# A change to a kernel

A Trainium2 kernel in Tile. Each change is traced through the code before it is run; then its result is given, and at the end why.

## The inputs

From the reference program:

~~~python
D_MODEL = 1024
BATCH = 1
SEQ = 1024
DEPTH = 2
GRID_W = 64
CTX_LEN = 256
CHUNK = 128
WINDOW = 128
HEAD_DIM = 64
N_GROUPS = 4
GROUP_WIDTH = D_MODEL // N_GROUPS
MIX_WIDTH = N_GROUPS * GROUP_WIDTH
N_HEADS = GROUP_WIDTH // HEAD_DIM
N_KV_HEADS = N_HEADS // 2
KV_WIDTH = N_KV_HEADS * HEAD_DIM
IN_SPLITS = (2 * GROUP_WIDTH, GROUP_WIDTH,
             GROUP_WIDTH, GROUP_WIDTH, GROUP_WIDTH, GROUP_WIDTH,
             GROUP_WIDTH, KV_WIDTH, KV_WIDTH, GROUP_WIDTH,
             GROUP_WIDTH, KV_WIDTH, KV_WIDTH, GROUP_WIDTH)
IN_WIDTH = 11 * GROUP_WIDTH + 4 * KV_WIDTH
ROPE_BASE = 10000.0
RMS_EPS = 1e-6
ATTN_SCALE = HEAD_DIM ** -0.5
NEG_INF = -1e30
kernel_name = 'hybrid_parallel_group_flow_block'
_drawn_inputs = setup_inputs
def setup_inputs(seed: int = 0) -> dict:
    key = jax.random.key(seed)
    ks = jax.random.split(key, 20)
    f32 = jnp.float32
    nrm = lambda k, shape, s: jax.random.normal(k, shape, f32) * s
    base_rate = jnp.asarray(np.log(-np.log(1.0 - 2.0 ** (-5.0 - np.arange(N_HEADS)))), f32)
    return {
        'x': nrm(ks[0], (BATCH, SEQ, D_MODEL), 1.0),
        'c': nrm(ks[1], (BATCH, D_MODEL), 1.0),
        'ctx': nrm(ks[2], (BATCH, CTX_LEN, D_MODEL), 1.0),
        'c_ctx': nrm(ks[3], (D_MODEL,), 1.0),
        'norm_gain': 1.0 + nrm(ks[4], (DEPTH, D_MODEL), 0.02),
        'w_mod': nrm(ks[5], (DEPTH, D_MODEL, 3 * D_MODEL), 0.5 * D_MODEL ** -0.5),
        'b_mod': nrm(ks[6], (DEPTH, 3 * D_MODEL), 0.01),
        'w_in': nrm(ks[7], (DEPTH, D_MODEL, IN_WIDTH), D_MODEL ** -0.5),
        'w_out': nrm(ks[8], (DEPTH, MIX_WIDTH, D_MODEL), MIX_WIDTH ** -0.5),
        'mlp_mix': nrm(ks[9], (DEPTH, N_HEADS, CHUNK, CHUNK), CHUNK ** -0.5),
        'mlp_bias': 1.0 + nrm(ks[10], (DEPTH, N_HEADS, CHUNK), 0.1),
        'ret_decay_fwd': base_rate + nrm(ks[11], (DEPTH, N_HEADS), 0.05),
        'ret_decay_bwd': base_rate + nrm(ks[12], (DEPTH, N_HEADS), 0.05),
        'ret_norm': 1.0 + nrm(ks[13], (DEPTH, N_HEADS, HEAD_DIM), 0.02),
        'attn_q_norm': 1.0 + nrm(ks[14], (DEPTH, HEAD_DIM), 0.02),
        'attn_k_norm': 1.0 + nrm(ks[15], (DEPTH, HEAD_DIM), 0.02),
        'swa_q_norm': 1.0 + nrm(ks[16], (DEPTH, HEAD_DIM), 0.02),
        'swa_k_norm': 1.0 + nrm(ks[17], (DEPTH, HEAD_DIM), 0.02),
        'swa_sink': nrm(ks[18], (DEPTH, N_HEADS), 0.5),
    }
def setup_inputs(seed=0):
    import zlib
    import numpy as np
    out = dict(_drawn_inputs(seed))
    spreads = {}
    factors = {'norm_gain': 8.0,
     'b_mod': 5.959,
     'mlp_bias': 5.8,
     'ret_norm': 52.703,
     'attn_q_norm': 8.0,
     'attn_k_norm': 8.0,
     'swa_q_norm': 8.0,
     'swa_k_norm': 8.0,
     'swa_sink': 8.0}
    for name, (base, spread) in spreads.items():
        noise = np.random.default_rng([zlib.crc32(name.encode()), seed]).standard_normal(out[name].shape)
        drawn = base * np.exp(spread * noise) if base else spread * noise
        out[name] = jnp.asarray(drawn.astype(out[name].dtype))
    for name, factor in factors.items():
        out[name] = (out[name] * factor).astype(out[name].dtype)
    return out
~~~

## The kernel

This version passes the check below. Parts that the changes do not touch are left out, as marked.

~~~python
import heapq
from collections import deque
from contextlib import ExitStack
import numpy as np
import concourse.bacc as bacc
import concourse.bass as bass
import concourse.tile as tile
from concourse import mybir
from concourse.bass_utils import run_bass_kernel_spmd
F32 = mybir.dt.float32
F32R = mybir.dt.float32r
BF16 = mybir.dt.bfloat16
F16 = mybir.dt.float16
AF = mybir.ActivationFunctionType
ALU = mybir.AluOpType
AX = mybir.AxisListType
DEPTH = 2
# ... lines 18 to 24 stand in the diff
MASKS = [None, None, 0, None, 1]
PLAN = ("W0", "W1", "X0", "X1", "B1", "N1", "F1", "X2", "B0", "N0", "W2", "N2", "F0", "Z1", "Z2", "R0", "W3", "Z0", "M01", "B2", "S0",
        "M02", "X3", "W4", "M00", "F2", "N3", "R1", "B3", "P01", "F3", "R3", "Z3", "M11", "P02", "W5", "X4", "S1", "P00", "M10", "B4", "M12", "R2",
        "M03", "M13", "P11", "F4", "B5", "N4", "P03", "S2", "W6", "P12", "W7", "P10", "L", "F5", "Z4", "M20", "M22", "P13", "M04", "M21", "B6",
        "B7", "M24", "M23", "S3", "F6", "M14", "P21", "F7", "M32", "K", "P22", "M30", "M31", "M34", "P20", "P23", "P04", "P30", "P31", "P14", "P32",
        "M33", "P24", "P33", "P34")
GAP = 2
CHAIN = (1, 1, 1, 1)
PM = 6
TERMS = ((0, 0), (0, 1), (1, 0))
CHUNKS = ((0, 4), (4, 4), (8, 2))
P_SCALE = 16384.0
P_LOG = float(np.log(P_SCALE))
QK_SCALE = 4096.0
GELU_C = 0.7978845608028654
# ... lines 40 to 46 stand in the diff
    for p in range(2):
        a, b = r(128 * p, 128 * p + 128), r(64 * p, 64 * p + 64)
        cols[f"C{p}"] = np.concatenate([1792 + a, 2048 + b, 2176 + b])
        cols[f"D{p}"] = np.concatenate([2560 + a, 2816 + b, 2944 + b])
        cols[f"ua{p}"] = np.concatenate([a, 512 + a])
        cols[f"Bb{p}"] = np.concatenate([768 + a, 1536 + a])
    return cols
def _constants():
    f = np.float32
    p = np.arange(128)
    parts = {}
    parts["ident"] = np.eye(128, dtype=f)
    sel = np.zeros((128, 2), f)
    sel[[0, 32, 64, 96], 0] = 1.0
    sel[[1, 33, 65, 97], 1] = 1.0
    parts["sel"] = sel
    parts["colj"] = np.stack([127 - p, p], axis=1).astype(f)
    t = np.arange(1024)
    inv = (f(1.0) / (f(10000.0) ** (np.arange(0, 32, 2, dtype=f) / f(32)))).astype(f)
    ar = (t // 64).astype(f)[:, None] * inv[None, :]
    ac = (t % 64).astype(f)[:, None] * inv[None, :]
    ang = np.concatenate([ar, ar, ac, ac], axis=-1).astype(f)
    sign = np.where((np.arange(64) % 32) < 16, -1.0, 1.0)
    for name, a in (("cos", np.cos(ang.astype(np.float64))), ("sin", np.sin(ang.astype(np.float64)) * sign)):
        a = a.astype(f).reshape(8, 128, 64)
        parts[name] = np.concatenate([a[:, :, :32].transpose(1, 0, 2).reshape(128, 256), a[0, :, 32:]], axis=1)
    d = p[None, :] - p[:, None]
    parts["da"] = np.maximum(d, 0).astype(f)
    parts["db"] = np.maximum(-d, 0).astype(f)
    parts["rf"] = np.broadcast_to(p[None, :] + 1, (128, 128)).astype(f)
    parts["rb"] = np.broadcast_to(128 - p[None, :], (128, 128)).astype(f)
    mask = np.zeros((128, 5, 128), f)
    i, j = p[:, None], p[None, :]
    mask[:, 2] = np.where(j >= i, 0.0, -1e30)
    mask[:, 4] = np.where(j <= i, 0.0, -1e30)
    parts["mask"] = mask.reshape(128, 640)
    where, n = {}, 0
    for k, a in parts.items():
        where[k] = (n, n + a.shape[1])
        n += a.shape[1]
    return np.concatenate(list(parts.values()), axis=1).astype(f), where
def build(nc, tc, A, dbg=None):
    with ExitStack() as es, tc.manual_schedule():
        Program(nc, tc, A, es, dbg or {}).run()
class Program:
    def __init__(self, nc, tc, A, es, dbg):
        self.tc, self.A = tc, A
        self.V, self.S, self.G, self.T, self.SP = dbg.get("engines", (nc.vector, nc.scalar, nc.gpsimd, nc.tensor, nc.sync))
        pool = lambda n, **k: es.enter_context(tc.tile_pool(name=n, bufs=1, **k))
        self.cp, self.wp, self.gp = pool("const"), pool("w"), pool("gen")
        self.dp = pool("scratch", space=bass.MemoryType.DRAM)
        self.pp = pool("ps", space=bass.MemoryType.PSUM)
        self.uid = 0
        self.n = self.seq = self.next = 0
        self.due, self.jobs = [], deque()
        self.lc = [None] * DEPTH
        self.mods = [{} for _ in range(DEPTH)]
        self.ready = [-1] * NT
# ... lines 105 to 117 left out
    def tile(self, pool, shape, dt, tag, n, bufs=1):
        return pool.tile(list(shape), dt, tag=tag, name=self.nm(n), bufs=bufs)
    def ga(self, shape=(128, 512), dt=F32, n="ga"):
        return self.tile(self.gp, shape, dt, "ga", n, BUFS["ga"])
    def gv(self, shape=(128, 512), dt=F32, n="gv"):
        return self.tile(self.gp, shape, dt, "gv", n, BUFS["gv"])
    def gg(self, shape=(128, 512), dt=F32, n="gg"):
        return self.tile(self.gp, shape, dt, "gg", n, BUFS["gg"])
    def gd(self, shape=(128, 512), dt=F32, n="gd"):
        return self.tile(self.gp, shape, dt, "gd", n, BUFS["gd"])
    def sm(self, e, n="sm"):
        return self.tile(self.gp, (128, 8 if e == "g" else 16), F32, "sm" + e, n, BUFS["sm"])
    def pj(self, n="pj"):
        return self.tile(self.pp, (128, 512), F32, "pj", n, 2)
    def pm(self, n="pm", hold=1):
        for i in range(hold + 1):
            self.banks[self.n + i] = self.banks.get(self.n + i, 0) + 1
        return self.tile(self.pp, (128, 512), F32, "pm", n, PM)
    def later(self, d, fn):
        self.seq += 1
        heapq.heappush(self.due, (self.n + d, self.seq, fn))
# ... lines 139 to 145 left out
    def hook(self):
        self.n += 1
        while self.due and self.due[0][0] <= self.n:
            heapq.heappop(self.due)[2]()
        self.lows = [x for x in self.lows if x > self.n + CHAIN[0]]
        if self.jobs and self.n >= self.next and self.banks.get(self.n, 0) + 3 <= PM and len(self.lows) < 2:
            self.lows.append(self.n + sum(CHAIN))
            fn, gap = self.jobs.popleft()
            fn()
            self.next = max(self.next, self.n - 2) + gap
    def drain(self):
        while self.due or self.jobs:
            self.hook()
    def load_raw(self, g, q):
        if g < len(self.groups):
            r = self.raws[g, q] = self.tile(self.wp, (128, 512), F32, "raw", "raw", 4)
# ... lines 162 to 170 left out
    def next_group(self, mod=None):
# ... lines 172 to 175 left out
        if mod is not None:
            box = {}
            self.later(5, lambda: self.mod_load(mod, box))
            def products():
                self.mod_products(mod, box["raw"], box)
# ... lines 181 to 193 left out
    def unit_a(self, W, pair, last=False, layer=None, tiles=(0, 1)):
        ps = self.pj("ua")
        tail = self.tail() if last else {}
        steps = [(i, k) for k in range(KT) for i in tiles] if last else [(i, k) for i in tiles for k in range(KT)]
        for j, (i, k) in enumerate(steps):
            if j % 4 == 0:
                self.hook()
# ... lines 201 to 207 left out
    def unit_b(self, W, b, ch, last=False):
        t0, n = CHUNKS[ch]
        ps = self.pj("ub")
        tail = self.tail() if last else {}
        for k in range(KT):
            if k % (2 if n == 4 else 4) == 0:
                self.hook()
# ... lines 215 to 220 left out
    def constants(self):
# ... lines 222 to 243 left out
        self.HT = cp.tile([128, NT, KT, 2, 128], F32R, name="HT")
        dp = self.dp
        self.x1 = dp.tile([NL, 128, 1024], F32, name="x1")
        self.mxd = [dp.tile([NT, 128, KT, 128], F32, name=f"mxd{l}") for l in range(DEPTH)]
        self.gated = [dp.tile([2, 1024], F32, name=f"gate{l}") for l in range(DEPTH)]
        self.sgd = [dp.tile([2, 2, 128, NT * 128], F32, name=f"silu{l}") for l in range(DEPTH)]
        self.svd = [dp.tile([2, 128, NT * 128], F32, name=f"svt{l}") for l in range(DEPTH)]
    def more_constants(self):
        cw, c = self.cw, self.A["consts"]
        self.SP.dma_start(out=self.cst[:, self.first:], in_=c[:, self.first:self.small])
        for o, w in ((0, 512), (512, 128)):
            mf = self.gd(n="mf")
# ... lines 256 to 264 left out
    def mod_load(self, mod, box):
        l, n = mod
        box["raw"] = []
        for q in range(4):
            r = self.tile(self.wp, (128, 512), F32, "raw", "raw", 4)
            self.SP.dma_start(out=r.rearrange("p (a b) -> p a b", a=2), in_=self.A["wmod"][l, n][:, 2 * q:2 * q + 2, :])
            box["raw"].append(r)
        if n >= 8:
            o = 256 * (n - 8)
            box["gb"] = self.gd(n="gb")
            self.SP.dma_start(out=box["gb"][0:2, 0:256], in_=self.A["bmodgate"][l][:, o:o + 256])
    def mod_products(self, mod, raw, box):
        ps = box["ps"] = self.pm("mod")
        for h in range(2):
            for q in range(4):
                self.T.matmul(ps[32 * q:32 * q + 32, 0:256], self.cond[:, 2 * q + h, :], raw[q][:, 256 * h:256 * h + 256],
                              start=(h == 0), stop=(h == 1))
    def mod_evac(self, mod, box):
        box["ms"] = self.ga(n="ms")
        self.S.activation(box["ms"][:, 0:256], box["ps"][:, 0:256], AF.Copy)
    def mod_finish(self, mod, box):
# ... lines 286 to 288 left out
        if n < 8:
# ... lines 290 to 295 left out
            else:
                t = self.sm("v", "mt")
# ... lines 298 to 301 left out
        else:
            self.T.matmul(pc[0:2, 0:256], self.sel, ms[:, 0:256], start=True, stop=True)
            gb = box["gb"]
            box["go"] = self.gv(n="go")
# ... lines 306 to 311 left out
    def rstd(self, ss, n, inv):
        t, r = self.sm("g", "rt"), self.sm("g", "rr")
# ... lines 314 to 316 left out
    def evac(self, ps, n=512):
        o = self.ga(n="ev")
# ... lines 319 to 323 left out
    def norm_pair(self, l, pair, xr, steps, ss, x):
        V, S, G = self.V, self.S, self.G
        m, c = self.mods[l], (0 if pair < 4 else 1)
        st = self.sm("v", "nss")
        V.reduce_sum(st[:, 0:2], ss.rearrange("p (n i) -> p i n", i=2), axis=AX.X)
        r = self.rstd(st[:, 0:2], 2, 1.0 / 1024)
# ... lines 330 to 339 left out
        def shift(q, pt):
            k0 = 2 * q
            hf = self.ga(n="hf")
# ... lines 343 to 349 left out
            V.tensor_copy(hi, hv)
            self.e("hlow").tensor_sub(lo, hv, hi.bitcast(F32))
            if q == 3:
                self.ready[2 * pair] = self.ready[2 * pair + 1] = l
        for q in range(4):
            self.later(steps[0] + q * steps[3], lambda q=q: part(q))
    def layer_consts(self, l):
        A, V, S, SP, cp = self.A, self.V, self.S, self.SP, self.cp
        lc = self.lc[l] = {}
        t = lambda shape, n, tag=None: self.tile(cp, shape, F32, tag or n, n)
        mr = self.gd(n="mixr")
        SP.dma_start(out=mr.rearrange("p (h j) -> p h j", h=4), in_=A["mix"][l].rearrange("h i j -> i h j"))
        lt = t((128, 410), "lconst")
        SP.dma_start(out=lt[:, 0:406], in_=A["lconst"][l])
        gains = {"C": lt[:, 0:192], "D": lt[:, 192:384]}
        mb, rn, lg, lq, sk = (lt[:, i:j] for i, j in ((384, 388), (388, 390), (390, 398), (398, 402), (402, 410)))
        lc["gain"], lc["c"] = gains, {}
        lc["sink"], lc["nsink"], lc["mbias"], lc["rn"] = sk[:, 0:4], sk[:, 4:8], mb, rn
        self.later(3 if l else 1, lambda: self.layer_tables(l, gains, rn, lg, lq, sk, mr))
    def layer_tables(self, l, gains, rn, lg, lq, sk, mr):
        V, S, cp, lc = self.V, self.S, self.cp, self.lc[l]
        t = lambda shape, n, tag=None: self.tile(cp, shape, F32, tag or n, n)
        for typ in "CD":
            gn, mx = gains[typ], t((128, 8), f"gmx{typ}")
            g3 = gn.rearrange("p (h d) -> p h d", d=64)
            V.tensor_reduce(mx[:, 0:3], g3, axis=AX.X, op=ALU.max, apply_absolute_value=True)
            V.tensor_scalar(mx[:, 0:3], mx[:, 0:3], 1.0 / QK_SCALE, 1e-30, ALU.mult, ALU.max)
            V.reciprocal(mx[:, 3:6], mx[:, 0:3])
            V.tensor_mul(g3, g3, mx[:, 3:6].unsqueeze(2).to_broadcast([128, 3, 64]))
            V.tensor_scalar(mx[:, 6:7], mx[:, 1:2], mx[:, 2:3], 0.125, ALU.mult, ALU.mult)
            V.tensor_scalar(mx[:, 7:8], mx[:, 6:7], -1.0, None, ALU.mult)
            lc["c"][typ] = (mx[:, 6:7], mx[:, 7:8])
        V.tensor_scalar(sk[:, 4:8], sk[:, 0:4], -1.0, None, ALU.mult)
        V.tensor_scalar(rn, rn, 0.5, None, ALU.mult)
        mt = lc["mixT"] = t((128, 4, 128), "mixT")
        kd = t((128, 2, 4), "kd")
        S.activation(lg, lg, AF.Exp)
        S.activation(lq, lq, AF.Exp)
        V.tensor_scalar(lg, lg, -1.0, None, ALU.mult)
        V.tensor_scalar(lq, lq, -1.0, None, ALU.mult)
        cd = t((128, 4), "cd")
        S.activation(cd, lq, AF.Exp, scale=128.0)
        for fb in range(2):
            V.tensor_scalar(kd[:, fb, :], lg[:, 4 * fb:4 * fb + 4], self.colj[:, fb:fb + 1], None, ALU.mult)
        S.activation(kd, kd, AF.Exp)
        lc["kd"], lc["cd"], lc["lg"], lc["lq"] = kd, cd, lg, lq
        def mix():
            pt = self.pm("mixp")
            self.turn(pt, mr, 4, "mix")
            V.tensor_copy(mt.rearrange("p h j -> p (h j)"), pt)
        self.later(7, mix)
    def decay_tables(self, l):
        V, S, lc = self.V, self.S, self.lc[l]
        tab = self.gd(n="tab")
        self.SP.dma_start(out=tab, in_=self.A["consts"][:, self.cw["da"][0]:self.cw["da"][0] + 512])
        da, db, rf, rb = (tab[:, 128 * i:128 * i + 128] for i in range(4))
        dec = lc["dec"] = self.tile(self.gp, (128, 4, 128), F32, "vf", "dec", 1)
        qd = lc["qd"] = self.tile(self.ap, (128, 2, 2, 128), F32, "vh", "qd", 2)
        lg, lq = lc["lg"], lc["lq"]
        def products():
            for h in range(4):
                tb = self.gv(n="tb")
                V.tensor_scalar(tb[:, :128], db, lg[:, 4 + h:5 + h], None, ALU.mult)
                V.scalar_tensor_tensor(dec[:, h, :], da, lg[:, h:h + 1], tb[:, :128], ALU.mult, ALU.add)
            self.later(3, exps)
        def exps():
            S.activation(dec, dec, AF.Exp)
            for p in range(2):
                for fb in range(2):
                    S.activation(qd[:, p, fb, :], rf if fb == 0 else rb, AF.Exp, scale=lq[:, 2 * p + fb:2 * p + fb + 1])
        self.later(3, products)
    def nchunks(self):
        return 2 if self.last else 3
    def order(self):
        return (0, 1) if self.last else (2, 0, 1)
    def branches(self, l):
        self.l, self.last = l, l == DEPTH - 1
        st = {}
        for gi, g in enumerate(GROUPS):
            mod = None
            if l == 0 and 1 <= gi <= 12:
                mod = (0, 7 + gi) if gi < 5 else (1, gi - 5)
            elif l == 1 and 1 <= gi < 5:
                mod = (1, 7 + gi)
            start = l == 0 and gi == 0
            W = None if start else self.next_group(mod)
            if l == 1 and gi == 0:
                self.later(3, lambda: self.layer_consts(l))
            if l == 0 and gi == 4:
                self.later(8, lambda: self.mod_setup(1))
            p = int(g[-1]) if g[-1].isdigit() else 0
            if g[0] in "CD":
                self.qkv_group(W, g[0], p, start)
            elif g in ("gg", "sg"):
                self.gate_group(W, 0 if g == "gg" else 1)
            elif g == "v":
                self.v_group(W)
# ... lines 447 to 457 stand in the diff
        self.finish_branches()
    def qkv_group(self, W, typ, p, start=False):
        V, S, G = self.V, self.S, self.G
        l = self.l
        vf = self.tile(self.gp, (128, NT, 64), F32, "vf", "vf", 1)
        inv = self.tile(self.gp, (128, 1), F32, f"inv{typ}{p}", "inv", 1)
        qk, vh = None, None
        def context(ps):
            kvT = self.evac(ps, 256)
            self.when_bank(2, lambda: back(kvT))
        def back(kvT):
            pt = self.pm("kvx")
            self.turn(pt, kvT, 2, "kvx")
            self.later(1, lambda: first(4, pt, 1))
        def first(pair, ps, nh=3):
            w = 64 * nh
            raw = self.evac(ps, 2 * w + 128)[:, :2 * w + 128].rearrange("p (t c) -> p t c", t=2)
            sq = self.ga((128, 2, w), n="sq")
            S.activation(sq, raw[:, :, 0:w], AF.Square)
            S.activation(vf[:, 2 * pair:2 * pair + 2, :], raw[:, :, w:w + 64], AF.Copy)
            self.later(1, lambda: second(pair, raw, sq, nh))
        def second(pair, raw, sq, nh):
# ... lines 480 to 486 stand in the diff
            V.tensor_mul(qn.rearrange("p t (h d) -> p t h d", d=64), raw[:, :, 0:w].rearrange("p t (h d) -> p t h d", d=64),
                         r[:, 0:2 * nh].rearrange("p (t h) -> p t h", t=2).unsqueeze(3).to_broadcast([128, 2, nh, 64]))
# ... lines 489 to 495 stand in the diff
            for c, t in enumerate((a[:, 2 * pair:2 * pair + 2, :].unsqueeze(2), a[:, 8:9, :].unsqueeze(2))):
                E.tensor_mul(out[:, :, :, 32 * c:32 * c + 32], x[:, :, :, 32 * c:32 * c + 32], t.to_broadcast([128, 2, 3, 32]))
        def fourth(pair, qg):
            sw = self.ga((128, 12, 2, 16), n="sw")
            qv = qg.rearrange("p t (a b f) -> p (t a) b f", b=2, f=16)
            for b in range(2):
                S.activation(sw[:, :, b, :], qv[:, :, 1 - b, :], AF.Copy)
            qr = self.gv((128, 2, 192), n="qr")
            turned_by(V, qr.rearrange("p t (h d) -> p t h d", d=64), qg.rearrange("p t (h d) -> p t h d", d=64), self.cos, pair)
            self.later(1, lambda: fifth(pair, sw, qr))
        def fifth(pair, sw, qr):
            rt = self.gg((128, 2, 192), n="rt")
            turned_by(G, rt.rearrange("p t (h d) -> p t h d", d=64), sw.rearrange("p (t h a) b f -> p t h (a b f)", t=2, h=3), self.sin, pair)
            self.later(0, lambda: added(pair, qr, rt))
        def added(pair, qr, rt):
# ... lines 511 to 517 stand in the diff
            if nh == 3:
                S.activation(st[:, :, 0:2, 0:64], q4, AF.Copy)
            S.activation(kv(2), k4, AF.Copy)
            self.later(1, lambda: seventh(pair, st, q4, k4, kv))
        def seventh(pair, st, q4, k4, kv):
            nonlocal qk
            if qk is None:
                qk = self.tile(self.ap, (128, NT, 4, 128), F16, "qkt", "qkt", 2)
            if q4 is not None:
                self.e("qlow").tensor_sub(st[:, :, 0:2, 64:128], q4, st[:, :, 0:2, 0:64])
            self.e("klow").tensor_sub(kv(3), k4, kv(2))
            self.later(1, lambda: turned(pair, st, q4 is None))
        def turned(pair, st, keys):
            if keys:
                for t in range(2):
                    self.SP.dma_start_transpose(out=qk[:, 2 * pair + t, 2:4, :], in_=st[:, t, 2:4, :].rearrange("p b j -> p (b j)"))
            else:
                self.SP.dma_start_transpose(out=qk[:, 2 * pair:2 * pair + 2, :, :].rearrange("p t b j -> p (t b) j"),
                                            in_=st.rearrange("p t b j -> p (t b j)"))
        def largest():
            vm = self.sm("v", "vm")
            V.tensor_reduce(vm[:, 0:1], vf.rearrange("p t d -> p (t d)"), axis=AX.X, op=ALU.max, apply_absolute_value=True)
            self.when_bank(2, lambda: spread(vm))
        def spread(vm):
            pt = self.pm("vx", 2)
            self.T.matmul(pt[:, 0:128], vm[:, 0:1].to_broadcast([128, 128]), self.ident, start=True, stop=True)
            self.later(1, lambda: scales(pt))
        def scales(pt):
            vs = self.sm("v", "vs")
            V.reduce_max(vs[:, 2:3], pt[:, 0:128], axis=AX.X)
            V.tensor_scalar(vs[:, 0:1], vs[:, 2:3], 1.0 / P_SCALE, 1e-30, ALU.mult, ALU.max)
            V.reciprocal(vs[:, 1:2], vs[:, 0:1])
            V.tensor_scalar(inv, vs[:, 0:1], 0.5, None, ALU.mult)
            self.later(1, lambda: split(vs))
        def split(vs):
            nonlocal vh
            vh = self.tile(self.ap, (128, NT, 128), F16, "vh", "vh", 2)
            S.activation(vh[:, :, 0:64], vf, AF.Identity, scale=vs[:, 1:2], bias=self.zero)
            self.later(1, lambda: V.scalar_tensor_tensor(vh[:, :, 64:128], vf, vs[:, 1:2], vh[:, :, 0:64], ALU.mult, ALU.subtract))
        def queue():
            for ch in range(self.nchunks()):
                t0, n = CHUNKS[ch]
                box = {}
                for t in range(t0, t0 + n):
                    self.attend(typ, p, qk, lambda: vh, inv, t, t0, n, box)
        if start:
            self.start(first)
        pairs = () if start else (4, 0, 1, 2, 3) if self.last and (typ, p) != ("C", 0) else range(5)
        for pair in pairs:
            if self.last and pair == 4:
                context(self.unit_b(W, 1, 2, pair == pairs[-1]))
# ... lines 569 to 576 stand in the diff
            keys, masks = [8, 9], [None] * 2
        elif typ == "C":
            keys, masks = list(range(NT)), [None] * NT
        else:
            keys, masks = [8, 9, t], [None] * 3
            if t > 0:
                keys.insert(2, t - 1)
                masks.insert(2, 0)
            if t < NL - 1:
                keys.append(t + 1)
                masks.append(1)
        if len(keys) == NT:
            for h in range(2):
                self.jobs.append((lambda h=h: self.scores(typ, p, qk, vh, inv, t, t0, n, box, [h], keys, masks), GAP))
        else:
            self.jobs.append((lambda: self.scores(typ, p, qk, vh, inv, t, t0, n, box, [0, 1], keys, masks), GAP))
    def scores(self, typ, p, qk, vh, inv, t, t0, n, box, heads, keys, masks):
        V, S, G, T, SP = self.V, self.S, self.G, self.T, self.SP
        l, lc, nk = self.l, self.lc[self.l], len(keys)
        nh, ws, w = len(heads), 128 * nk, 128 * nk * len(heads)
        parts = [keys] * 2 if nh == 2 else [keys[:5], keys[5:]]
        sp = [self.pm("S", CHAIN[0]) for _ in range(0, w, 512)]
        for s in range(nh):
            i = 0
            while i < nk:
                o, m = s * nk + i, 1
                while i + m < nk and keys[i + m] == keys[i] + m and (o + m) % 4:
                    m += 1
                for b in (2, 3):
                    c = 128 * (o % 4)
                    T.matmul(sp[o // 4][:, c:c + 128 * m], qk[:, t, heads[s], :], qk[:, keys[i]:keys[i] + m, b, :], start=(b == 2), stop=(b == 3))
                i += m
        self.later(CHAIN[0], lambda: largest())
        def largest():
            cn = lc["c"][typ][1]
            mx = self.sm("v", "mx")
            P = self.tile(self.ap, (128, 1280), F32, "P", "P", 2)
            col = 4
            for s in range(nh):
                first, i = col, 0
                while i < nk:
                    o, m = s * nk + i, 1
                    mk = self.mask_of(masks, i, 1)
                    while i + m < nk and (o + m) % 4 and self.mask_of(masks, i, m + 1) is not None:
                        m += 1
                        mk = self.mask_of(masks, i, m)
                    c = 128 * (o % 4)
                    V.tensor_tensor_reduce(out=P[:, 128 * o:128 * (o + m)], in0=sp[o // 4][:, c:c + 128 * m], in1=mk,
                                           scale=1.0, scalar=-3e38, op0=ALU.add, op1=ALU.max, accum_out=mx[:, col:col + 1])
                    col += 1
                    i += m
                top = mx[:, first:first + 1]
                if col > first + 1:
# ... lines 630 to 633 left out
                else:
                    V.tensor_scalar(mx[:, s:s + 1], top, cn, lc["nsink"][:, 2 * p + heads[s]:2 * p + heads[s] + 1], ALU.mult, ALU.min)
            if typ == "D":
                V.tensor_scalar(mx[:, 0:nh], mx[:, 0:nh], P_LOG, None, ALU.add)
            self.later(CHAIN[1], lambda: exp(P, mx))
        def exp(P, mx):
            if "sum" not in box:
                box["sum"] = self.sm("s", "sum")
            for s, h in enumerate(heads):
                sv, col = box["sum"], 2 * (t - t0) + h
                S.activation(P[:, ws * s:ws * s + ws], P[:, ws * s:ws * s + ws], AF.Exp, scale=lc["c"][typ][0], bias=mx[:, s:s + 1], accum_out=sv[:, col:col + 1])
                if typ == "D":
                    S.activation(sv[:, 8 + col:9 + col], lc["sink"][:, 2 * p + h:2 * p + h + 1], AF.Exp, bias=mx[:, s:s + 1])
            self.later(CHAIN[2], lambda: high(P))
        def high(P):
            hls, o = [], 0
            for ks in parts:
                m = 128 * len(ks)
                HL = self.tile(self.ap, (128, 1280), F16, "HL", "HL", 4)
# ... lines 653 to 656 left out
        def low(P, hls):
            pt = self.tile(self.ap, (128, 2, 10, 128), F16, "PT", "PT", 3)
# ... lines 659 to 665 left out
        def values(pt):
            if vh() is None:
# ... lines 668 to 670 left out
            for i, ks in enumerate(parts):
                s = i if nh == 2 else 0
                for j, kt in enumerate(ks):
                    for pl in range(2):
                        m = 128 - 64 * pl
                        T.matmul(O[:, 128 * s:128 * s + m], pt[:, i, pl * len(ks) + j, :], vh()[:, kt, 0:m],
                                 start=(s == i and j == 0 and pl == 0),
                                 stop=(j == len(ks) - 1 and pl == 1 and (nh == 2 or i == 1)))
            self.later(1, lambda: out(O))
        def out(O):
            if "M" not in box:
                box["M"] = self.ga(n="M")
            M, c = box["M"], 128 * (t - t0) + 64 * heads[0]
            ov = O[:, :128 * nh].rearrange("p (h s d) -> p h s d", h=nh, s=2)
            mv = M[:, c:c + 64 * nh].rearrange("p (h d) -> p h d", h=nh)
            S.activation(mv, ov[:, :, 0, :], AF.Copy)
            self.later(0, lambda: add(M, mv, ov))
        def add(M, mv, ov):
            V.tensor_add(mv, mv, ov[:, :, 1, :])
            if t == t0 + n - 1 and heads[-1] == 1:
                gt = self.gd(n="gt")
                SP.dma_start(out=gt[:, :128 * n], in_=self.sgd[l][0 if typ == "C" else 1, p, :, 128 * t0:128 * (t0 + n)])
                sv, rs = box["sum"], self.sm("v", "rs")
# ... lines 694 to 705 left out
        def gate(pt, gt):
            m = self.gv(n="mg")
# ... lines 708 to 720 left out
    def silu2(self, ps, n, then):
        raw = self.evac(ps, n)
        th = self.ga(n="th")
        self.S.activation(th[:, :n], raw[:, :n], AF.Tanh, scale=0.5)
        def fin():
            o = self.gv(n="sl")
            self.V.scalar_tensor_tensor(o[:, :n], th[:, :n], 1.0, raw[:, :n], ALU.add, ALU.mult)
            then(o)
        self.later(2, fin)
    def gelu2(self, ps, n, then):
        raw = self.evac(ps, n)
        w = self.ga(n="gsq")
        self.S.activation(w[:, :n], raw[:, :n], AF.Square)
        def poly():
            self.e("gelu1").tensor_scalar(w[:, :n], w[:, :n], 0.044715, 1.0, ALU.mult, ALU.add)
            self.e("gelu2").tensor_mul(w[:, :n], w[:, :n], raw[:, :n])
            self.S.activation(w[:, :n], w[:, :n], AF.Tanh, scale=GELU_C)
            self.later(2, fin)
        def fin():
            o = self.gv(n="ge")
            self.V.scalar_tensor_tensor(o[:, :n], w[:, :n], 1.0, raw[:, :n], ALU.add, ALU.mult)
# ... lines 742 to 751 left out
    def v_group(self, W):
        V, S, T = self.V, self.S, self.T
        lc = self.lc[self.l]
        def mix(g, pair):
            mo = self.pm("mo")
            mv, gv = (a.rearrange("p (c h d) -> p c h d", c=2, d=64) for a in (mo, g))
            for h in range(4):
                T.matmul(mv[:, :, h, :], lc["mixT"][:, h, :], gv[:, :, h, :], start=True, stop=True)
            self.later(0, lambda: bias(mo, pair))
        def bias(mo, pair):
            sv = self.gv(n="sv")
            for c in range(2):
                V.scalar_tensor_tensor(sv[:, 256 * c:256 * c + 256].rearrange("p (h d) -> p h d", d=64),
                                       mo[:, 256 * c:256 * c + 256].rearrange("p (h d) -> p h d", d=64), 0.5,
                                       lc["mbias"].unsqueeze(2).to_broadcast([128, 4, 64]), ALU.mult, ALU.add)
# ... lines 767 to 778 left out
        for pair in pairs:
            ps = self.unit_a(W, pair, last=pair == 3)
            self.gelu2(ps, 512, lambda g, pair=pair: self.later(1, lambda: mix(g, pair)))
    def ua_group(self, W, p):
        V, G, l = self.V, self.G, self.l
        for ch in self.order():
# ... lines 785 to 789 left out
            def got_g(g, box=box, t0=t0, n=n, w=w):
                m = self.gv(n="mm")
                V.scalar_tensor_tensor(m[:, :w], box["u"][:, :w], 0.25, g[:, :w], ALU.mult, ALU.mult)
                sv = self.gd(n="svl")
# ... lines 794 to 808 left out
    def ret_v_group(self, W, st):
        vt = st["v"] = self.tile(self.ap, (128, NT, 256), F32, "qkt", "vt", 2)
        for pair in (4, 0, 1, 2, 3):
            ps = self.unit_a(W, pair, last=pair == 3)
            self.S.activation(vt[:, 2 * pair:2 * pair + 2, :].rearrange("p t c -> p (t c)"), ps, AF.Copy)
    def ret_k_group(self, W, st):
        V, S, T, lc = self.V, self.S, self.T, self.lc[self.l]
        kT = st["k"] = self.tile(self.ap, (128, 2, NT * 128), F32, "qkt", "kT", 2)
        vt = st["v"]
        kvs = [self.tile(self.ap, (128, NT, 2, 64), F32, "P", "kv", 2) for _ in range(2)]
        sts = st["st"] = [self.tile(self.ap, (128, NT, 2, 64), F32, "PT", "st", 3) for _ in range(2)]
        st["S"] = set()
# ... lines 821 to 825 left out
        def scale(p, ch, pk):
# ... lines 827 to 829 left out
            V.tensor_mul(kf[:, 0, :n], pkv, lc["kd"][:, 0, 2 * p:2 * p + 2].unsqueeze(1).unsqueeze(3).to_broadcast([128, n, 2, 64]))
            for h in range(2):
                S.activation(kf[:, 1, :n, h, :], pkv[:, :, h, :], AF.Identity, scale=lc["kd"][:, 1, 2 * p + h:2 * p + h + 1], bias=self.zero)
# ... lines 833 to 844 left out
        def keep(p, ch, po):
# ... lines 846 to 853 left out
            else:
                scan(p, range(6, 9), range(2, 5))
                self.later(1, lambda: scan(p, (), range(5, 9)))
                self.later(1, lambda: st["S"].add(p))
        def scan(p, fwd, bwd):
            steps = [(0, fs[s], fs[s + 1]) for s in fwd], [(1, bs[s], bs[s + 1]) for s in bwd]
            both = [x for i in range(max(map(len, steps))) for y in steps for x in y[i:i + 1]]
            for fb, a, b in both:
                V.scalar_tensor_tensor(sts[p][:, b, fb, :], sts[p][:, a, fb, :], lc["cd"][:, 2 * p + fb:2 * p + fb + 1],
# ... lines 863 to 869 left out
    def ret_out_group(self, W, p, st):
        V, S, G, T, lc = self.V, self.S, self.G, self.T, self.lc[self.l]
        order = ((1, 0) if p == 0 else (0, 1)) if self.last else (2, 0, 1)
        kT, vt, states = st["k"][:, p, :], st["v"], st["st"][p]
        def ready(qT, ch, box):
            if p not in st["S"] or st.get("busy"):
                self.later(1, lambda: ready(qT, ch, box))
                return
            st["busy"] = True
            t0, n = CHUNKS[ch]
            pcs = [self.pm("sc", 2) for _ in range(2)]
            for t in range(t0, t0 + n):
                for h in range(2):
                    i = 128 * (t - t0)
                    T.matmul(pcs[h][:, i:i + 128], kT[64 * h:64 * h + 64, 128 * t:128 * t + 128],
                             qT[64 * h:64 * h + 64, i:i + 128], start=True, stop=True)
            qf = []
            for fb, E in ((0, V), (1, G)):
                q = self.tile(self.ap, (128, 512), F32, "HL", "qf", 4)
                E.tensor_mul(q[:, :128 * n].rearrange("p (t j) -> p t j", t=n), qT[:, :128 * n].rearrange("p (t j) -> p t j", t=n),
                             lc["qd"][:, p, fb, :].unsqueeze(1).to_broadcast([128, n, 128]))
                qf.append(q)
            self.later(1, lambda: decay(pcs, qf, ch, box))
        def decay(pcs, qf, ch, box):
            n = CHUNKS[ch][1]
            sc = self.tile(self.ap, (128, 2, 512), F32, "kf", "sc", 2)
            for h in range(2):
                V.tensor_mul(sc[:, h, :128 * n].rearrange("p (t j) -> p t j", t=n), pcs[h][:, :128 * n].rearrange("p (t j) -> p t j", t=n),
                             lc["dec"][:, 2 * p + h, :].unsqueeze(1).to_broadcast([128, n, 128]))
            self.later(1, lambda: outs(sc, qf, ch, box))
        def outs(sc, qf, ch, box):
            t0, n = CHUNKS[ch]
            st["busy"] = False
            ys = [self.pm("y", 6) for _ in range(2)]
            for i in range(n):
                o = slice(64 * i, 64 * i + 64)
                for h in range(2):
                    T.matmul(ys[h][:, o], sc[:, h, 128 * i:128 * i + 128], vt[:, t0 + i, 128 * p + 64 * h:128 * p + 64 * h + 64], start=True, stop=False)
                for fb in range(2):
                    for h in range(2):
                        r = slice(64 * h, 64 * h + 64)
                        T.matmul(ys[h][:, o], qf[fb][r, 128 * i:128 * i + 128], states[r, t0 + i, fb, :], start=False, stop=fb == 1)
            self.later(1, lambda: squares(ys, ch, box))
        def squares(ys, ch, box):
            n = CHUNKS[ch][1]
            sq = self.ga(n="ysq")
            for h in range(2):
                S.activation(sq[:, :128 * n].rearrange("p (t h d) -> p t h d", h=2, d=64)[:, :, h, :],
                             ys[h][:, :64 * n].rearrange("p (t d) -> p t d", d=64), AF.Square)
            self.later(1, lambda: sums(ys, sq, ch, box))
        def sums(ys, sq, ch, box):
            n = CHUNKS[ch][1]
            s8 = self.sm("v", "ys")
            V.reduce_sum(s8[:, :2 * n], sq[:, :128 * n].rearrange("p (t d) -> p t d", d=64), axis=AX.X)
            r = self.rstd(s8[:, :2 * n], 2 * n, 1.0 / 64)
# ... lines 925 to 931 stand in the diff
                V.tensor_mul(yv[:, :, h, :], ys[h][:, :64 * n].rearrange("p (t d) -> p t d", d=64), rv[:, :, h].unsqueeze(2).to_broadcast([128, n, 64]))
            self.later(1, lambda: turn(yr, ch, box))
        def turn(yr, ch, box):
            yt = self.pm("yt")
            self.turn(yt, yr, CHUNKS[ch][1], "y")
            self.later(1, lambda: gate(yt, ch, box))
        def gate(yt, ch, box):
            t0, n = CHUNKS[ch]
            w = 128 * n
            m = self.gv(n="ym")
            V.scalar_tensor_tensor(m[:, :w], yt[:, :w], lc["rn"][:, p:p + 1], box["rg"][:, :w], ALU.mult, ALU.mult)
            self.later(2, lambda: self.store_mixed(BLOCKS[f"B{p}"], t0, n, m))
        for ch in order:
            box = {}
            qT = self.evac(self.unit_b(W, 0, ch), 128 * CHUNKS[ch][1])
            self.later(1, lambda qT=qT, ch=ch, box=box: ready(qT, ch, box))
            ps = self.unit_b(W, 1, ch, ch == order[-1])
            def got(o, box=box):
                box["rg"] = o
            self.silu2(ps, 128 * CHUNKS[ch][1], got)
    def split_mixed(self, t0, n, k0, nk, src):
        hi, lo = (self.HT[:, t0:t0 + n, k0:k0 + nk, s, :] for s in range(2))
        if nk == 1:
            hi, lo, src = (a.rearrange("p t k j -> p (t k) j") for a in (hi, lo, src))
        elif n == 1:
            hi, lo, src = (a.rearrange("p t k j -> p (t k) j") for a in (hi, lo, src))
        self.S.activation(hi, src, AF.Copy)
        self.e("mlow").tensor_sub(lo, src, hi.bitcast(F32))
    def load_mixed(self, t, k0, nk):
        mr = self.gd(n="mr")
        self.SP.dma_start(out=mr[:, :128 * nk], in_=self.mxd[self.l][t, :, k0:k0 + nk, :].rearrange("p k j -> p (k j)"))
        self.later(2, lambda: self.split_mixed(t, 1, k0, nk, mr[:, :128 * nk].rearrange("p (t k j) -> p t k j", t=1, k=nk)))
    def finish_branches(self):
        while self.jobs:
            self.hook()
    def project(self, l, x_in):
        V, G, SP, A, last = self.V, self.G, self.SP, self.A, self.last
        npair = 4 if last else 5
        rp = self.swap(f"res{l}")
        if True:
            XR = [rp.tile([128, 2, 1024], F32, name=f"xr{l}_{i}") for i in range(npair)]
            gb = [rp.tile([128, 1024], F32, name=f"gb{l}_{c}") for c in range(1 if last else 2)]
            if not last:
                room = [rp.tile([128, 2, 1024], F32, name="xn")] + XR
            self.squares = [rp.tile([128, 8], F32, name=f"sq{l}_{i}") for i in range(0 if last else npair)]
            def load_gate(c, lo, hi):
                SP.dma_start(out=gb[c][:, lo:hi], in_=self.gated[l][c:c + 1, lo:hi].to_broadcast([128, hi - lo]))
            def load_x(pair, lo, hi):
                SP.dma_start(out=XR[pair][:, :, lo:hi], in_=x_in(pair)[:, :, lo:hi])
            self.later(1, lambda: load_gate(0, 0, 256))
            self.later(10, lambda: load_gate(0, 256, 1024))
            if not last:
                self.later(8, lambda: load_gate(1, 0, 256))
# ... lines 985 to 1000 left out
    def residual(self, l, n, pair, tiles, ps, xr, gb, room):
        m, i = len(tiles), tiles[0]
        tm = self.gv((128, 2, 256), n="tm")[:, 0:m, :]
# ... lines 1004 to 1010 left out
        else:
            ss = self.squares[pair]
            def squares():
                for i in range(2):
                    self.S.activation(self.ga((128, 512), BF16, n="junk")[:, 0:256], xs[:, i, :], AF.Square, accum_out=ss[:, 2 * n + i:2 * n + i + 1])
# ... lines 1016 to 1031 left out
    def start(self, first):
        A, V, S, G, T, SP = self.A, self.V, self.S, self.G, self.T, self.SP
# ... lines 1034 to 1040 left out
        def stats(pair):
            x = xt[pair]
            ss = self.sm("sv"[pair % 2], "nss")
            for i in range(2):
                if pair % 2:
                    V.tensor_tensor_reduce(out=self.gv((128, 1024), BF16, n="junk"), in0=x[:, i, :], in1=x[:, i, :], scale=1.0, scalar=0.0,
                                           op0=ALU.mult, op1=ALU.add, accum_out=ss[:, i:i + 1])
                else:
                    S.activation(self.ga((128, 1024), BF16, n="junk"), x[:, i, :], AF.Square, accum_out=ss[:, i:i + 1])
# ... lines 1050 to 1059 left out
        def modulate(q, pair):
# ... lines 1061 to 1066 left out
            hf = self.ga(n="hf")
# ... lines 1068 to 1085 left out
        def behind(q, pair):
            if q == 3:
                last(pair)
                self.hook()
# ... lines 1090 to 1092 left out
        def last(n):
            if n == 0:
                self.ready = [0] * NT
# ... lines 1096 to 1111 left out
def layout(x, c, ctx, c_ctx, norm_gain, w_mod, b_mod, w_in, w_out, mlp_mix, mlp_bias,
# ... lines 1113 to 1116 left out
    perm = np.concatenate([cols[g] for g in GROUPS])
# ... lines 1118 to 1120 left out
    pair = np.stack([f.reshape(2, 2, 2), b.reshape(2, 2, 2)], axis=-1)
# ... lines 1122 to 1146 left out
~~~

## The check

Each version is built for the chip and then run in the instruction-level simulator with its race detector on. The run must end, and the outputs must be finite and agree with the reference within bounds. A version can fail by a data race, a semaphore race, a deadlock, NaN or inf, wrong values, a read of memory that it has not written, or a refusal by the build. The simulator fills memory that was never written with NaN and refuses most reads of bytes that still belong to an earlier tile. Tile gives a tile its slot at its first write; tiles of one tag take their slots in the order in which the code first writes them, while other ready work may be reordered; a deadlock over slots is found when the kernel is built.

## Change 1, to the kernel above

~~~diff
--- before.py
+++ after.py
@@ -18,7 +18,7 @@
 NL = 8
 NT = 10
 KT = 8
-GROUPS = ["C0", "gg", "C1", "sg", "D0", "v", "D1", "ua0", "Bv", "Bk", "Bb0", "Bb1", "ua1"]
+GROUPS = ["C0", "gg", "C1", "sg", "D0", "D1", "v", "ua0", "Bv", "Bk", "Bb0", "Bb1", "ua1"]
 BLOCKS = {"A0": 0, "B0": 1, "B1": 2, "C0": 3, "C1": 4, "D0": 5, "D1": 6, "A1": 7}
 BLOCK_ORDER = [0, 2, 3, 4, 5, 6, 7, 1]
 NG = len(GROUPS)
@@ -40,7 +40,7 @@
 LOWS = (8, 6)
 ENGINES = {"qslow0": "G", "qslow1": "G", "sclow0": "V", "sclow1": "V", "qlow": "V", "klow": "G", "wilow0": "G", "wilow1": "G", "wilow2": "G", "wilow3": "G", "wtlow0": "G", "wtlow1": "V", "wtlow2": "G", "wtlow3": "V", "wolow0": "G", "wolow1": "G", "wolow2": "G", "wolow3": "G", "gelu1": "G", "gelu2": "V",
            "hlow": "V", "msum": "G", "ynorm": "V", "res": "V", "rope": "G", "mlow": "V"}
-BUFS = {"ga": 5, "gv": 4, "gg": 2, "gd": 4, "sm": 4}
+BUFS = {"ga": 4, "gv": 5, "gg": 2, "gd": 4, "sm": 4}
 def _group_columns():
     r = np.arange
     cols = {"gg": r(2304, 2560), "sg": r(3072, 3328), "v": r(256, 512), "Bk": r(1024, 1280), "Bv": r(1280, 1536)}
@@ -447,11 +447,11 @@
             elif g[:2] == "ua":
                 self.ua_group(W, p)
             elif g == "Bv":
+                while self.jobs:
+                    self.hook()
                 self.later(8, lambda: self.decay_tables(l))
                 self.ret_v_group(W, st)
             elif g == "Bk":
-                while self.jobs:
-                    self.hook()
                 self.ret_k_group(W, st)
             else:
                 self.ret_out_group(W, p, st)
@@ -480,7 +480,7 @@
             ss = self.sm("v", "ss")
             V.reduce_sum(ss[:, 0:2 * nh].rearrange("p (t h) -> p t h", t=2), sq.rearrange("p t (h d) -> p t h d", d=64), axis=AX.X)
             r = self.rstd(ss[:, 0:2 * nh], 2 * nh, 1.0 / 64)
-            self.later(2, lambda: third(pair, raw, r, nh))
+            self.later(1, lambda: third(pair, raw, r, nh))
         def third(pair, raw, r, nh):
             w = 64 * nh
             qn = self.gv((128, 2, w), n="qn")
@@ -489,7 +489,7 @@
             qg = self.gg((128, 2, w), n="qg")
             G.tensor_mul(qg, qn, self.lc[l]["gain"][typ][:, 192 - w:192].unsqueeze(1).to_broadcast([128, 2, w]))
             if pair < 4:
-                self.later(2, lambda: fourth(pair, qg))
+                self.later(1, lambda: fourth(pair, qg))
             else:
                 self.later(1, lambda: sixth(pair, qg, nh))
         def turned_by(E, out, x, a, pair):
@@ -511,7 +511,7 @@
             self.e("rope").tensor_add(qr, qr, rt)
             self.later(2, lambda: sixth(pair, qr))
         def sixth(pair, qr, nh=3):
-            st = self.tile(self.gp, (128, 2, 4, 128), F16, "st", "st", 2)
+            st = self.ga((128, 2, 4, 128), F16, n="st")
             q4 = qr[:, :, 0:128].rearrange("p t (h d) -> p t h d", d=64) if nh == 3 else None
             k4 = qr[:, :, 64 * nh - 64:64 * nh].unsqueeze(2).to_broadcast([128, 2, 2, 64])
             kv = lambda b: st[:, :, b, :].rearrange("p t (u d) -> p t u d", u=2)
@@ -569,8 +569,8 @@
             else:
                 first(pair, self.unit_a(W, pair, last=pair == pairs[-1], layer=l))
         late = 4 if self.last and pairs[-1] == 4 else 0
-        self.later(late + (15 if start else 3), largest)
-        self.later(late + (24 if start else 12), queue)
+        self.later(late + (20 if start else 3), largest)
+        self.later(late + (22 if start else 10), queue)
     def attend(self, typ, p, qk, vh, inv, t, t0, n, box):
         l = self.l
         if t >= NL:
@@ -925,7 +925,7 @@
             self.later(2, lambda: scale(ys, r, ch, box))
         def scale(ys, r, ch, box):
             n = CHUNKS[ch][1]
-            yr = self.tile(self.ap, (128, 512), F32, "vh", "yr", 2)
+            yr = self.gv(n="yr")
             yv = yr[:, :128 * n].rearrange("p (t h d) -> p t h d", h=2, d=64)
             rv = r[:, :2 * n].rearrange("p (t h) -> p t h", h=2)
             for h in range(2):
~~~

### Trace

1. Hunks in order.
 - GROUPS: D1 moves directly behind D0, and v follows. This touches the order of first writes in tags ga and gv, and how far apart those in vf, qkt, vh are.
 - BUFS: ga goes from 5 to 4, gv from 4 to 5.
 - branches: the loop that empties `self.jobs` moves from before Bk to before Bv.
 - second and third: delays go from 2 to 1.
 - sixth: `st` moves from its own tag of 2 slots to ga.
 - largest and queue: start delays become 20 and 22; the others stay 3 and become 10.
 - scale: `yr` moves from tag vh to gv.

2. Space. `st` is 2·4·128 F16 = 2048 bytes per partition, and ga's (128,512) F32 is also 2048. Two st slots go, ga loses one and gv gains one, so the gen pool shrinks. The largest gv tile seen is unchanged. This closes on the sizes.

3. Operands. `yr` is (128,512) F32 under both tags, written by VectorE and read by `self.turn`. `st` keeps its shape and F16 type, and every engine that touched it still sees SBUF. No new PSUM or GpSimd pairing appears. `st` plane 0 is unwritten when nh is 1, but `turned` then reads only `st[:, t, 2:4, :]`, so no unwritten byte is read.

4. mod indices. They depend on `gi` (`mod = (0, 7 + gi) if gi < 5 else (1, gi - 5)`), not on the group's name, so the swap leaves them whole. `layout` builds `perm` from GROUPS, so weight columns follow the order.

5. Does D1's `qk` find a slot? Tag qkt has 2: C0, C1, D0, D1 in turn, so D1 needs C1's score matmuls finished. Take the end of C0 in layer 0 as hook 0. A group is about 20 hooks: a unit_a has 16 steps and a hook every 4, and there are five pairs. C0's queue arrives at 22 with 8·2+2 = 18 jobs, and C1's 18 follow. At GAP 2, with the short catch-up that `max(self.next, self.n - 2)` allows, the last C1 scores come near hook 90. D1 starts near 80; its first `turned` is at 84 plus first, second, third, fourth, fifth, added, sixth, seventh, about 92. The margin that the v group used to give is gone, but by this count the scores come first. PSUM bank limits could delay some jobs, so this is tight rather than broken.

6. Does D1's `vf` find a slot? `vf = self.tile(self.gp, (128, NT, 64), F32, "vf", "vf", 1)` has one slot. Before the change every C or D group was followed by a group without a vf: gg, sg, v, ua0. Now D1 follows D0, so the old tile's last reads must be placed against the new tile's first write.

7. Old tile. Let D0 end at hook N in layer 0. `late` is 0, because `self.last` is false. `self.later(late + (20 if start else 3), largest)` puts `largest` at N+3, where VectorE reads vf. `spread` runs through `when_bank`, with a delay of 2, at N+5 at the earliest. `self.later(1, lambda: scales(pt))` gives N+6, and `self.later(1, lambda: split(vs))` gives N+7. There ScalarE reads D0's vf: `S.activation(vh[:, :, 0:64], vf, AF.Identity, ...)`. VectorE reads it once more at N+8. These delays are lower bounds.

8. New tile. D1's first unit is `unit_a` of pair 0, whose printed loop calls `self.hook()` at j = 0, 4, 8 and 12, reaching N+4. On return, `first(pair, ...)` runs at once, without a `later`: `S.activation(vf[:, 2 * pair:2 * pair + 2, :], raw[:, :, w:w + 64], AF.Copy)`. So ScalarE's first write of D1's vf is traced at N+4, three hooks before ScalarE's read of D0's vf at N+7.

9. Can the order be saved by an extra hook? Four more hooks would be needed for VectorE's read at N+8, and three for ScalarE's. Lines 172 to 175 of `next_group` and 201 to 207 of `unit_a` are left out; the printed lines show no wait on vf. `layer=l` may wait on `self.ready`, but in layer 0 `last(0)` sets `self.ready = [0] * NT`, so such a test would already be met.

10. What happens there? The copy needs the only vf slot. That slot is freed when D0's `split` has read it. The split's activation stands behind the copy on ScalarE under `tc.manual_schedule()`, and the Trainium skill says the ScalarE queue is strict FIFO. The copy waits for the split, and the split waits behind the copy. This is a cycle over a slot, unless the scheduler is free to hoist the split.

11. Layer 1. D0's pairs are (4,0,1,2,3), so `late` is 0 and the split is again at N+7 or later. D1 begins with `context(self.unit_b(W, 1, 2, ...))`, 2 hooks; then `back` two hooks later, and `first(4, pt, 1)` one hook later, so vf may be written from about N+5. The same inversion occurs.

12. Do the other vf users fare better? `dec` shares the tag. `decay_tables` is at 8 hooks into Bv, behind v, ua0 and the emptying of the jobs, so D1's split has long run. Closed by v and ua0 between. The C pairs are still separated by gg and sg.

13. Tags vh and qkt after D1. `vt` takes a qkt slot in Bv only after all jobs are issued, so the moved loop closes that. `qd` uses vh after the same loop, and `yr` no longer competes for it.

14. ga with 4 slots. raw lives from `first` to `third`, two hooks now; sq one hook; sw about one; st from sixth to its DMA, two hooks or more. M lives across a whole chunk of jobs: `box["M"] = self.ga(n="M")`. raw, sq or sw, st and M can fill four slots, so a second inversion is possible. Parts of the users are left out, so this stays a possibility.

15. Weighing. No race or wrong address was found; Tile orders accesses. The certain-looking fault is the vf slot: D1's copy at N+4 ahead of D0's split at N+7 on one in-order engine, with one slot. The ga pressure and the thin qkt margin point the same way but come second. The forecast is a deadlock found when the kernel is built; a pass would need hidden hooks or a scheduler that reorders ScalarE's work.

Verdict before the run: it deadlocks (chance of passing: 22 in 100).

### Result

The version deadlocked.

~~~text
DeadlockException: Deadlock detected!
Tile vf_721_3781 (needed by I-3973, InstActivation from kernel.py::477) is waiting for a slot of tag 'vf' of pool 'gen' (bufs=1); all of that tag's slots are held by vf_546_2854.
Tile mod_792_4164 (needed by I-4165, InstMatmult from kernel.py::280) is waiting for a slot of tag 'pm' of pool 'ps' (bufs=6); all of that tag's slots are held by O_758_3975, O_778_4075, S_775_4054, S_776_4055, S_777_4056, S_788_4141.
If the tiles on a line above must be live at the same time, raise bufs= for their tag or give some of them another tag.
  line 1143, in kernel: with tile.TileContext(nc) as tc:
~~~

## Trying a fix

Steps 6 to 10 found it: `vf_721`, D1's, is needed by I-3973 at line 477 while `vf_546`, D0's, holds the one slot. The `GROUPS` line set it off. A second vf slot keeps that order; `dec` shares the tag and needs the same count.

~~~diff
--- before.py
+++ after.py
@@ -404,5 +404,5 @@
         self.SP.dma_start(out=tab, in_=self.A["consts"][:, self.cw["da"][0]:self.cw["da"][0] + 512])
         da, db, rf, rb = (tab[:, 128 * i:128 * i + 128] for i in range(4))
-        dec = lc["dec"] = self.tile(self.gp, (128, 4, 128), F32, "vf", "dec", 1)
+        dec = lc["dec"] = self.tile(self.gp, (128, 4, 128), F32, "vf", "dec", 2)
         qd = lc["qd"] = self.tile(self.ap, (128, 2, 2, 128), F32, "vh", "qd", 2)
         lg, lq = lc["lg"], lc["lq"]
@@ -460,5 +460,5 @@
         V, S, G = self.V, self.S, self.G
         l = self.l
-        vf = self.tile(self.gp, (128, NT, 64), F32, "vf", "vf", 1)
+        vf = self.tile(self.gp, (128, NT, 64), F32, "vf", "vf", 2)
         inv = self.tile(self.gp, (128, 1), F32, f"inv{typ}{p}", "inv", 1)
         qk, vh = None, None
~~~

D1's copies get a free slot, so D0's split behind them can run; the mod tile's wait for pm likely follows from the same stall. The slot adds 2560 bytes per partition, less than the 4096 that the two st slots gave up. The risks left are D1's first `turned` near hook 92 against C1's last scores, also near 90, and four ga slots holding raw, sq, st and M. A pass is somewhat likelier than not. Chance of passing: 62 in 100.

The patched version passed the check.

The run confirms that a second vf slot is enough for the build and every other part of the check; the patched version was not run on a chip. It cures the fault and keeps all of the change, giving up 2560 bytes per partition. Restoring v between D0 and D1 in `GROUPS` is another place to mend, untested. That the pm line was knock-on agrees with the pass, and no run tested the raised count of `dec` alone.

## Why change 1 failed

The deciding rule rests on the code, the message and in-order issue on ScalarE: when a tile's first write has to wait for a read of the old tile in its slot, that read may neither stand behind the write on the same engine nor depend on work that does. In the passing kernel the v group stood between D0 and D1, and its hooks ran D0's `split` before D1's first copy.

On a chip. The build stops while the instructions are being ordered, so no program exists and nothing reaches a chip.

The trace in hindsight. The verdict was right, for the right cause. Steps 6 to 8 and 10 decided it, and they hold: 16 steps with a hook every 4 are four hooks, against 3+2+1+1, which is seven, for the split.

Step 10 is loose where it frees the slot at the split's ScalarE read: VectorE's read at N+8, named in step 7, holds the slot too, and the cycle stands either way. Step 9 rested on left-out lines of `next_group` and `unit_a`; the deadlock fits its reading that they add no protection. Step 10's doubt about hoisting is settled: the order held.

The doubts in step 14 (ga at 4 with `st` inside) and step 5 (the thin qkt margin) are settled for this build: the patched version keeps both, together with the new group order, and passes. Step 11's inversion in layer 1 was not run separately.

To carry over. When a change makes two groups adjacent that share a one-slot tag, count hooks from the first group's end to each delayed read of that tile, and to the second group's first write. If, under `tc.manual_schedule()`, the write comes first on the engine that also does the read, the slot deadlocks. The same holds for a read on another engine that needs a result issued behind the write, as VectorE's read at N+8 needs the `vh` that ScalarE's split writes; a read elsewhere that depends on nothing behind the write only makes the write wait.
